# A change to a kernel

A Trainium2 kernel in raw Bass. Each change is traced through the code before it is run; then its result is given, and at the end why.

## The inputs

From the reference program:

~~~python
D_MODEL = 1024
BATCH = 1
SEQ = 2048
DEPTH = 1
N_META = 16
MLA_HEADS = 4
QK_NOPE_DIM = 128
QK_ROPE_DIM = 64
QK_HEAD_DIM = QK_NOPE_DIM + QK_ROPE_DIM
V_HEAD_DIM = 128
Q_LORA_RANK = 256
KV_LORA_RANK = 256
ROPE_THETA = 10000.0
Q_BLOCK = 128
DN_HEADS = 4
DN_HEAD_DIM = 128
DN_WIDTH = DN_HEADS * DN_HEAD_DIM
DN_CONV_WIDTH = 4
DN_CHUNK = 64
MIX_WIDTH = MLA_HEADS * V_HEAD_DIM + DN_WIDTH
IN_COLS = Q_LORA_RANK + KV_LORA_RANK + QK_ROPE_DIM + 3 * DN_WIDTH + DN_WIDTH + 2 * DN_HEADS
D_FF = 2816
FFN_CONV_WIDTH = 3
NORM_EPS = 1e-6
kernel_name = "hymba_mla_gdn_convglu_layer"
_drawn_inputs = setup_inputs
def setup_inputs(seed: int = 0) -> dict:
    key = jax.random.key(seed)
    ks = jax.random.split(key, 26)
    f32 = jnp.float32
    nrm = lambda k, shape, scale: jax.random.normal(k, shape, f32) * scale
    gain = lambda k, shape: 1.0 + 0.02 * jax.random.normal(k, shape, f32)
    Ld = DEPTH
    dt = jnp.exp(jax.random.uniform(ks[14], (Ld, DN_HEADS), f32, math.log(1e-3), math.log(1e-1)))
    return {
        "x": nrm(ks[0], (BATCH, SEQ, D_MODEL), 1.0),
        "meta_tokens": nrm(ks[1], (N_META, D_MODEL), 1.0),
        "attn_norm_w": gain(ks[2], (Ld, D_MODEL)),
        "w_in": nrm(ks[3], (Ld, D_MODEL, IN_COLS), D_MODEL ** -0.5),
        "q_a_norm_w": gain(ks[4], (Ld, Q_LORA_RANK)),
        "w_q_b": nrm(ks[5], (Ld, Q_LORA_RANK, MLA_HEADS * QK_HEAD_DIM), Q_LORA_RANK ** -0.5),
        "kv_a_norm_w": gain(ks[6], (Ld, KV_LORA_RANK)),
        "w_kv_b": nrm(ks[7], (Ld, KV_LORA_RANK, MLA_HEADS * (QK_NOPE_DIM + V_HEAD_DIM)), KV_LORA_RANK ** -0.5),
        "q_norm_w": gain(ks[8], (Ld, QK_HEAD_DIM)),
        "k_norm_w": gain(ks[9], (Ld, QK_HEAD_DIM)),
        "mla_out_norm_w": gain(ks[10], (Ld, V_HEAD_DIM)),
        "dn_conv_w": nrm(ks[11], (Ld, DN_CONV_WIDTH, 3 * DN_WIDTH), DN_CONV_WIDTH ** -0.5),
        "dn_A_log": jnp.log(jax.random.uniform(ks[12], (Ld, DN_HEADS), f32, 1.0, 16.0)),
        "dn_dt_bias": dt + jnp.log(-jnp.expm1(-dt)),
        "dn_out_norm_w": gain(ks[13], (Ld, DN_HEAD_DIM)),
        "w_out": nrm(ks[15], (Ld, MIX_WIDTH, D_MODEL), MIX_WIDTH ** -0.5),
        "ffn_norm_w": gain(ks[16], (Ld, D_MODEL)),
        "w_gate": nrm(ks[17], (Ld, D_MODEL, D_FF), D_MODEL ** -0.5),
        "w_up": nrm(ks[18], (Ld, D_MODEL, D_FF), D_MODEL ** -0.5),
        "ffn_conv_w": nrm(ks[19], (Ld, FFN_CONV_WIDTH, D_FF), FFN_CONV_WIDTH ** -0.5),
        "ffn_conv_b": nrm(ks[20], (Ld, D_FF), 0.01),
        "w_down": nrm(ks[21], (Ld, D_FF, D_MODEL), D_FF ** -0.5),
    }
def setup_inputs(seed=0):
    import zlib
    import numpy as np
    out = dict(_drawn_inputs(seed))
    spreads = {}
    factors = {'q_a_norm_w': 4.972,
     'kv_a_norm_w': 2.909,
     'q_norm_w': 4.541,
     'k_norm_w': 4.69,
     'mla_out_norm_w': 11.256,
     'dn_out_norm_w': 21.721,
     'ffn_norm_w': 4.694,
     'ffn_conv_b': 27.318}
    for name, (base, spread) in spreads.items():
        noise = np.random.default_rng([zlib.crc32(name.encode()), seed]).standard_normal(out[name].shape)
        drawn = base * np.exp(spread * noise) if base else spread * noise
        out[name] = __import__('jax').numpy.asarray(drawn.astype(out[name].dtype))
    for name, factor in factors.items():
        out[name] = (out[name] * factor).astype(out[name].dtype)
    return out
~~~

## The kernel

This version passes the check below. Parts that the changes do not touch are left out, as marked.

~~~python
from contextlib import ExitStack
import numpy as np
import concourse.bass as bass
from concourse import mybir
F32 = mybir.dt.float32
F32R = mybir.dt.float32r
ALU = mybir.AluOpType
ACT = mybir.ActivationFunctionType
AX = mybir.AxisListType
P = 128
SEQ = 2048
N_META = 16
L = N_META + SEQ
TILES = -(-L // P)
LP = TILES * P
D = 1024
KD = D // P
HEADS = 4
NOPE, ROPE, VD = 128, 64, 128
QK = NOPE + ROPE
HALF = ROPE // 2
LORA = 256
DNW = 512
CHUNK = 64
DN_PAD = (-N_META) % CHUNK
CHUNKS = (DN_PAD + L) // CHUNK
# ... lines 27 to 30 left out
TOKW = 2 * LORA + DNW + ROPE + 2 * HEADS
# ... lines 32 to 37 left out
    def step(t, nxt, prev):
        if nxt is not None and front:
            front(*nxt)
        if mid:
            mid(*t)
        if prev is not None and back:
            back(*prev)
# ... lines 45 to 73 left out
class Room:
    def __init__(self, nc, ctx, stage):
        self.nc, self.ctx, self.stage = nc, ctx, stage
    def sb(self, name, shape, dt=F32):
        return self.ctx.enter_context(self.nc.sbuf_tensor(f"{self.stage}_{name}", shape, dt))
    def ps(self, name, shape, dt=F32):
        return self.ctx.enter_context(self.nc.psum_tensor(f"{self.stage}_{name}", shape, dt))
    def sem(self, name):
        return self.nc.alloc_semaphore(f"{self.stage}_{name}")
    def sems(self, name, n=2):
        return [self.sem(f"{name}{i}") for i in range(n)]
def f(ap):
    return ap.bitcast(F32)
def make_identity(pool, ident, made):
    pool.memset(ident[:, :], 0.0).then_inc(made, 1)
    pool.wait_ge(made, 1)
    pool.affine_select(out=ident[:, :], in_=ident[:, :], compare_op=ALU.not_equal, fill=1.0, base=0,
                       pattern=[[-1, P]], channel_multiplier=1).then_inc(made, 1)
def stage_project(nc, A, S):
    with ExitStack() as ctx:
# ... lines 94 to 98 left out
        ident = r.sb("ident", [P, P])
# ... lines 100 to 104 left out
        tok = [r.sb(f"tok{i}", [P, TOKW]) for i in range(2)]
        junk = r.sb("junk", [P, D])
        ss = [r.sb(f"ss{i}", [P, 4]) for i in range(2)]
        pT = r.ps("pT", [P, KD, P])
        pP = [r.ps(f"pP{i}", [P, 3, 512]) for i in range(2)]
        w_loaded, w_half, w_ready = r.sems("w_loaded"), r.sem("w_half"), r.sem("w_ready")
        consts, id_made, head_loaded = r.sem("consts"), r.sem("id_made"), r.sem("head_loaded")
        x_loaded, x_sum, x_root, x_inv = r.sems("x_loaded"), r.sems("x_sum"), r.sems("x_root"), r.sems("x_inv")
        xn_ready, turned, hi_ready, u_ready = r.sems("xn_ready"), r.sems("turned"), r.sems("hi_ready"), r.sem("u_ready")
        projected, tok_ready = r.sems("projected"), r.sems("tok_ready")
        u_stored, tok_stored = r.sems("u_stored"), r.sems("tok_stored")
        block = ctx.enter_context(nc.Block())
        @block.sync
        def _(sp):
            sp.dma_start(gain[:, :], A["attn_norm_w"][0:1, :].to_broadcast([P, D])).then_inc(consts, 16)
            def load(t, s, u):
                sp.wait_ge(xn_ready[s], u)
                if isinstance(t, int) and t == 0:
                    sp.dma_start(xt[0][0:N_META, :], A["meta_tokens"]).then_inc(head_loaded, 16)
                    sp.dma_start(xt[0][N_META:P, :], A["x"][0, 0:P - N_META, :]).then_inc(x_loaded[0], 16)
                elif isinstance(t, int) and t == TILES - 1:
                    sp.dma_start(xt[s][0:L % P, :], A["x"][0, SEQ - L % P:SEQ, :]).then_inc(x_loaded[s], 16)
                else:
                    sp.dma_start(xt[s][:, :], A["x"][0, bass.ds(t * P - N_META, P), :]).then_inc(x_loaded[s], 16)
# ... lines 129 to 145 left out
        def _(pool):
            make_identity(pool, ident, id_made)
            def store(t, s, u):
                cols = bass.ds(t * P, P)
                pool.wait_ge(u_ready, t + 1)
                pool.dma_start(S["uT"][0, :, :, cols], f(u_hi[s][:, :, :])).then_inc(u_stored[s], 16)
                pool.dma_start(S["uT"][1, :, :, cols], f(u_lo[s][:, :, :])).then_inc(u_stored[s], 16)
                pool.wait_ge(tok_ready[s], u + 1)
                pool.dma_start(S["tok"][cols, :], tok[s][:, :]).then_inc(tok_stored[s], 16)
            tiles(pool, TILES, None, store)
            for s in range(2):
                pool.wait_ge(u_stored[s], 32 * ((TILES + 1 - s) // 2))
                pool.wait_ge(tok_stored[s], 16 * ((TILES + 1 - s) // 2))
        @block.scalar
        def _(act):
# ... lines 161 to 163 left out
            def front(t, s, u):
# ... lines 165 to 170 left out
                act.activation(ss[s][:, 1:2], ss[s][:, 0:1], ACT.Sqrt, bias=eps[:, :],
                               scale=1.0 / D).then_inc(x_root[s], 1)
# ... lines 173 to 227 left out
def stage_qkv(nc, A, S):
    with ExitStack() as ctx:
# ... lines 230 to 234 left out
        ident = r.sb("ident", [P, P])
# ... lines 236 to 267 left out
        consts, id_made, w_loaded = r.sem("consts"), r.sem("id_made"), r.sem("w_loaded")
        w_half, w_ready = r.sem("w_half"), r.sem("w_ready")
        trig_loaded, kg_ready = r.sems("trig_loaded"), r.sems("kg_ready")
        loaded, lat_sum, lat_root, lat_inv = r.sems("loaded"), r.sems("lat_sum"), r.sems("lat_root"), r.sems("lat_inv")
        latn_ready, lat_turned, l_hi_ready, l_ready = r.sems("latn_ready"), r.sems("lat_turned"), r.sems("l_hi_ready"), r.sems("l_ready")
        multiplied, q_out, kv_out = r.sems("multiplied"), r.sems("q_out"), r.sems("kv_out")
        squares, sums, sums_all, roots, inverses = r.sems("squares"), r.sems("sums"), r.sems("sums_all"), r.sems("roots"), r.sems("inverses")
        scaled, pool_step, q_rotated, k_turned, k_rotated = r.sems("scaled"), r.sem("pool_step"), r.sems("q_rotated"), r.sems("k_turned"), r.sems("k_rotated")
        turned, qx_ready, kx_ready, stored, v_stored = r.sems("turned"), r.sems("qx_ready"), r.sems("kx_ready"), r.sems("stored"), r.sems("v_stored")
        block = ctx.enter_context(nc.Block())
        @block.sync
        def _(sp):
# ... lines 280 to 287 left out
            def load(t, s, u):
                rows = bass.ds(t * P, P)
                sp.wait_ge(latn_ready[s], u)
                sp.wait_ge(kg_ready[s], u)
                sp.wait_ge(w_loaded, 32)
                sp.dma_start(lat[s][:, :], S["tok"][rows, 0:2 * LORA]).then_inc(loaded[s], 16)
                sp.dma_start(kpe[s][:, :], S["tok"][rows, 2 * LORA + DNW:2 * LORA + DNW + ROPE]).then_inc(loaded[s], 16)
# ... lines 295 to 298 left out
            def store(t, s, u):
                cols = bass.ds(t * P, P)
                sp.wait_ge(qx_ready[s], u + 1)
                sp.wait_ge(kx_ready[s], u + 1)
                sp.wait_ge(w_loaded, 32)
                for x, to in ((qx, S["qT"]), (kx, S["kT"])):
                    sp.dma_start(to[:, 0:NOPE, cols].rearrange("h d t -> d h t"), x[s][:, 0:4, :]).then_inc(stored[s], 16)
                    for odd in range(2):
                        rows = slice(odd * ROPE, odd * ROPE + ROPE)
                        heads = to.rearrange("(g o) d t -> o g d t", o=2)[odd]
                        sp.dma_start(heads[:, NOPE:QK, cols].rearrange("g d t -> d g t"),
                                     x[s][rows, 4:6, :]).then_inc(stored[s], 16)
# ... lines 311 to 321 left out
                def step(ins):
                    n[0] += 1
                    ins.then_inc(pool_step, 1)
# ... lines 325 to 349 left out
        def _(act):
# ... lines 351 to 353 left out
            def latents(t, s, u):
# ... lines 355 to 362 left out
                act.activation(st[s][:, 2:4], st[s][:, 0:2], ACT.Sqrt, bias=eps[:, :],
                               scale=1.0 / LORA).then_inc(lat_root[s], 1)
# ... lines 365 to 380 left out
            def head_roots(t, s, u):
                act.wait_ge(sums_all[s], u + 1)
                act.activation(hs[s][:, 1, :], hs[s][:, 0, :], ACT.Sqrt, bias=eps[:, :],
                               scale=1.0 / QK).then_inc(roots[s], 1)
# ... lines 385 to 391 left out
        def _(dve):
# ... lines 393 to 406 left out
            def rotary_key(t, s, u):
                dve.wait_ge(loaded[s], 32 * (u + 1))
                dve.wait_ge(k_turned[s], u)
                dve.tensor_tensor(kg[s][:, :], kpe[s][:, :], rope_gain[:, 1, :], ALU.mult).then_inc(kg_ready[s], 1)
            def latents_lo(t, s, u):
                dve.wait_ge(l_hi_ready[s], u + 1)
                dve.tensor_tensor(l_lo[s][:, :, :], pL[:, :, :], f(l_hi[s][:, :, :]), ALU.subtract).then_inc(l_ready[s], 1)
            def heads(t, s, u):
# ... lines 415 to 417 left out
                dve.tensor_reduce(hs[s][:, 0, 4:8], junk_k[:, :, :], AX.X, ALU.add).then_inc(sums[s], 1)
                dve.wait_ge(sums[s], u + 1)
                dve.tensor_scalar(hs[s][:, 0, 4:8], hs[s][:, 0, 4:8], st[s][:, 6:7], None, ALU.add).then_inc(sums_all[s], 1)
            def scale(t, s, u):
                dve.wait_ge(roots[s], u + 1)
                dve.reciprocal(hs[s][:, 2, :], hs[s][:, 1, :]).then_inc(inverses[s], 1)
                dve.wait_ge(inverses[s], u + 1)
                dve.wait_ge(turned[s], u)
# ... lines 426 to 430 left out
            def out(t, s, u):
                dve.wait_ge(qx_ready[s], u + 1)
                dve.wait_ge(stored[s], 96 * u)
# ... lines 434 to 437 left out
        def _(pe):
            pe.wait_ge(id_made, 2)
# ... lines 440 to 457 left out
            def out(t, s, u):
# ... lines 459 to 461 left out
                for h in range(HEADS):
                    pe.transpose(pX[:, 0, h, :], qn[s][:, h, 0:NOPE], ident[:, :])
                    pe.transpose(pX[:, 1, h, :], kn[s][:, h, :], ident[:, :])
                for g in range(2):
                    pe.transpose(pX[:, 2, g, :], qrope[s][:, 2 * g:2 * g + 2, :].rearrange("p h d -> p (h d)"), ident[:, :])
                    m = pe.transpose(pX[:, 2, 2 + g, :], krope[s][:, 2 * g:2 * g + 2, :].rearrange("p h d -> p (h d)"),
                                     ident[:, :])
                m.then_inc(turned[s], 1)
            steps(pe, TILES, (0, heads), (1, latents), (-1, out))
def plain(n, *parts):
    first, last = min(o for o, _ in parts), max(o for o, _ in parts)
    for t in range(-last, n - first):
# ... lines 474 to 479 stand in the diff
        MT, TAPS = 3 * DNW // P, 4
        NG, CG = 2, 3
        N = L // (NG * CG)
        YW = DT * P
        TURNED = 2 * DNW // P
        u_hi = r.sb("u_hi", [P, KD, L], F32R)
        u_lo = r.sb("u_lo", [P, KD, L], F32R)
# ... lines 487 to 489 left out
        ident = r.sb("ident", [P, P])
        taps_in = r.sb("taps_in", [TAPS * MT, P])
        taps = r.sb("taps", [P, TAPS * MT])
        raw = r.sb("raw", [P, TAPS - 1 + L])
        y = [r.sb(f"y{i}", [P, YW]) for i in range(2)]
        ob = r.sb("ob", [P, DT, P])
        pG = [r.ps(f"pG{i}", [P, CG, 512]) for i in range(NG)]
        pT = [r.ps(f"pT{i}", [P, 4, P]) for i in range(2)]
        consts, id_made, taps_turned, zeroed = r.sem("consts"), r.sem("id_made"), r.sem("taps_turned"), r.sem("zeroed")
        taps_ready, u_loaded = r.sem("taps_ready"), r.sems("u_loaded", 2 * NG)
        w_loaded, w_half, w_ready = r.sems("w_loaded"), r.sems("w_half"), r.sems("w_ready")
# ... lines 501 to 506 stand in the diff
        def column(t):
            return (t + DNW // P) % MT
        def turns_of(t):
# ... lines 510 to 512 left out
        block = ctx.enter_context(nc.Block())
        @block.sync
        def _(sp):
            sp.dma_start(taps_in[:, :], A["dn_conv_w"][0].rearrange("j (m p) -> (j m) p", p=P)).then_inc(consts, 16)
            def load(t, s, u):
                sp.wait_ge(w_ready[s], u)
                sp.wait_ge(consts, 16)
                at = C_QKV + column(t) * P
                sp.dma_start(w_raw[s][:, :, :], A["w_in"][0].rearrange("(k p) n -> p k n", p=P)[
                    :, :, at:at + P]).then_inc(w_loaded[s], 16)
                if t == 0:
                    for g in range(NG):
                        part = slice(g * CG * N, (g + 1) * CG * N)
                        for n, u_part in enumerate((u_hi, u_lo)):
                            for k in range(KD):
                                sp.dma_start(f(u_part[:, k, part]), S["uT"][n, :, k, part]).then_inc(u_loaded[2 * g + n], 16)
            def store(t, s, u):
                if column(t) < TURNED:
                    sp.wait_ge(active[s], u + 1)
                    sp.dma_start(S["yT"][(column(t) + HEADS) % (2 * HEADS)], y[s][:, :]).then_inc(y_stored[s], 16)
                if t < TURNED:
                    sp.wait_ge(out_act, ACT_QUADS * (t + 1))
                    sp.dma_start(S["dtok"][:, t * P:t * P + P].rearrange("(j p) d -> p j d", p=P), ob[:, :, :]).then_inc(stored, 16)
            plain(MT, (1, load), (-1, store))
            sp.wait_ge(stored, 16 * TURNED)
            for s in range(2):
                sp.wait_ge(y_stored[s], y_stores_of(MT + s))
        @block.gpsimd
        def _(pool):
            make_identity(pool, ident, id_made)
            pool.memset(raw[:, 0:TAPS - 1], 0.0).then_inc(zeroed, 1)
# ... lines 544 to 556 stand in the diff
                        act.wait_ge(convolved[1 - s], u + s)
                    o = TAPS - 1 + g * CG * N
                    act.activation(raw[:, o:o + CG * N].rearrange("p (c n) -> p c n", c=CG),
                                   pG[g][:, :, 0:N], ACT.Copy).then_inc(raw_out[g], 1)
            def silu(t, s, u):
                act.wait_ge(convolved[s], u + 1)
                act.activation(y[s][:, DN_PAD:DN_PAD + L], y[s][:, DN_PAD:DN_PAD + L], ACT.Silu).then_inc(active[s], 1)
            def copy(t, s, u):
                if t >= TURNED:
                    return
                if t:
                    act.wait_ge(stored, 16 * t)
                for q, blocks in QUADS[0::2]:
                    act.wait_ge(turned[s], turns_of(t) + q + 1)
                    if q == NQ - 1:
                        act.wait_ge(out_dve, DVE_QUADS * (t + 1))
# ... lines 573 to 578 stand in the diff
            dve.tensor_copy(taps[:, :], pT[0][:, 0, 0:TAPS * MT]).then_inc(taps_ready, 1)
            dve.wait_ge(taps_ready, 1)
            dve.wait_ge(zeroed, 5)
            def split(t, s, u):
# ... lines 583 to 588 stand in the diff
                    dve.wait_ge(turned[s], turns_of(t))
                if y_stores_of(t):
                    dve.wait_ge(y_stored[s], y_stores_of(t))
                acc = y[s][:, DN_PAD:DN_PAD + L]
                for j in range(TAPS):
                    tap = taps[:, j * MT + column(t):j * MT + column(t) + 1]
                    if j == 0:
                        dve.tensor_scalar(acc, raw[:, 0:L], tap, None, ALU.mult).then_inc(conv_step, 1)
                    else:
                        dve.wait_ge(conv_step, (TAPS - 1) * t + j)
                        m = dve.scalar_tensor_tensor(out=acc, in0=raw[:, j:j + L], scalar=tap, in1=acc,
                                                     op0=ALU.mult, op1=ALU.add)
                        m.then_inc(conv_step if j < TAPS - 1 else convolved[s], 1)
            def out(t, s, u):
                if t >= TURNED:
                    return
                if t:
                    dve.wait_ge(stored, 16 * t)
                for q, blocks in QUADS[1::2]:
                    dve.wait_ge(turned[s], turns_of(t) + q + 1)
                    dve.tensor_copy(ob[:, int(blocks[0]):int(blocks[-1]) + 1, :], pT[q % 2][:, 0:len(blocks), :]).then_inc(out_dve, 1)
            plain(MT, (1, split), (-1, out), (0, convolve))
        @block.tensor
        def _(pe):
# ... lines 613 to 618 stand in the diff
                    if t:
                        pe.wait_ge(raw_out[g], t)
# ... lines 621 to 629 left out
            def turn(t, s, u):
                if t >= TURNED:
                    return
# ... lines 633 to 638 stand in the diff
                            pe.wait_ge(out_act, ACT_QUADS * t + q // 2)
                    elif DVE_QUADS * t + q // 2:
                        pe.wait_ge(out_dve, DVE_QUADS * t + q // 2)
                    for n, j in enumerate(map(int, blocks)):
                        m = pe.transpose(pT[q % 2][:, n, :], y[s][:, j * P:j * P + P], ident[:, :])
                    m.then_inc(turned[s], 1)
# ... lines 645 to 647 left out
DT = -(-CHUNKS // 2)
UNITS = 4
NC = 2 * DT
GLB, NGC, ED, BETA = range(4)
KINDS = 4
# ... lines 653 to 808 stand in the diff
        UH = UNITS * C2
        STEPS = LEVELS - 1
        square_mask = [r.sb(f"square_mask{i}", [P, P]) for i in range(LEVELS + 1)]
        square_off = [r.sb(f"square_off{i}", [P, P]) for i in range(2)]
        level_of = [r.sb(f"level{i}", [P, C2]) for i in range(LEVELS)]
        ident = r.sb("ident", [P, C2])
        off = [r.sb(f"off{i}", [P, C2]) for i in range(2)]
        eps = r.sb("eps", [P, 1])
        q_log = r.sb("q_log", [P, 1])
        ones = r.sb("ones", [P, 1])
        sc = r.sb("sc", [P, KINDS, NC, 2])
        egl = r.sb("egl", [P, NC, 2, 2])
        kqT = [r.sb(f"kqT{i}", [P, 2 * HEADS, P]) for i in range(2)]
        kv = [r.sb(f"kv{i}", [P, 2, 4, P]) for i in range(2)]
        grow = [r.sb(f"grow{i}", [P, UNITS, C2]) for i in range(2)]
        gall = [r.sb(f"gall{i}", [P, UNITS, P]) for i in range(2)]
        sqk = r.sb("sqk", [P, UNITS, P])
        sqq = r.sb("sqq", [P, 2, HEADS, C2])
# ... lines 827 to 832 left out
        offs = [r.sb(f"offs{i}", [P, 2, UNITS, C2]) for i in range(2)]
        dec = r.sb("dec", [P, 2, UNITS, C2])
# ... lines 835 to 850 left out
        pB = r.ps("pB", [P, 512])
# ... lines 852 to 858 left out
        consts, pool_step, masks, cleared = r.sem("consts"), r.sem("pool_step"), r.sem("masks"), r.sem("cleared")
        loaded, squared, qn_done, sums, logs, roots = (
            r.sems(x) for x in ("loaded", "squared", "qn_done", "sums", "logs", "roots"))
# ... lines 862 to 868 left out
        ws, v_ready, ks, s_ready, o_done, o_out, stored = (
            r.sems(x) for x in ("ws", "v_ready", "ks", "s_ready", "o_done", "o_out", "stored"))
        block = ctx.enter_context(nc.Block())
        @block.sync
        def _(sp):
            sp.dma_start(sc[:, :, :, :], S["sc"]).then_inc(consts, 16)
            sp.dma_start(egl[:, :, :, :], S["egl"]).then_inc(consts, 16)
            def load(t, s, u):
# ... lines 877 to 891 left out
            def store(c):
                def run(t, s, u):
                    sp.wait_ge(o_out[c], t + 1)
                    sp.wait_ge(consts, 32)
                    rows = S["o_dn"][bass.ds(t * P + c * CHUNK, CHUNK), :].rearrange("t (g h d) -> h t g d", h=2, d=P)
                    for hh in range(2):
                        sp.dma_start(rows[hh], osb[c][HALVES[hh], :, :]).then_inc(stored[c], 16)
                return run
# ... lines 900 to 903 left out
        def _(pool):
            n = [0]
            def step(ins):
                n[0] += 1
                ins.then_inc(pool_step, 1)
            def settle():
                pool.wait_ge(pool_step, n[0])
            def keep(ap, pattern, base, mult, op, fill):
                settle()
                step(pool.affine_select(out=ap, in_=ap, compare_op=op, fill=fill, base=base, pattern=pattern,
                                        channel_multiplier=mult))
# ... lines 915 to 969 left out
            def scale(t, s, u):
# ... lines 971 to 999 left out
        def _(act):
# ... lines 1001 to 1032 left out
            def turned(t, s, u):
# ... lines 1034 to 1062 left out
        def _(dve):
# ... lines 1064 to 1077 left out
            def attention(t, s, u):
# ... lines 1079 to 1122 left out
        def _(pe):
# ... lines 1124 to 1134 left out
            def products(t, s, u):
                pe.wait_ge(loaded[s], 128 * (u + 1))
                pe.wait_ge(qk_ready[1 - s], u + s)
                for c in range(2):
                    cols = slice(c * CHUNK, c * CHUNK + CHUNK)
                    for gg in range(2):
                        for hh in range(2):
                            m = pe.matmul(pK[HALVES[hh], 2 * c + gg, :, :], kqT[s][:, 2 * gg + hh, cols],
                                          kqT[s][:, 2 * gg + hh::HEADS, cols], start=True, stop=True)
                m.then_inc(kk[s], 1)
# ... lines 1145 to 1241 left out
def stage_attention(nc, A, S):
    with ExitStack() as ctx:
        r = Room(nc, ctx, "at")
        QB = 4
        GW = QB * P
        GROUPS = SEQ // GW
# ... lines 1248 to 1251 left out
        NPS, NPT, NPX = 3, 3, 3
# ... lines 1253 to 1271 left out
        def finished(n, m):
            return [PIECES[ORDER[n + 1][1]][k][0] for k in issued(n, m) if PIECES[ORDER[n + 1][1]][k][4]]
# ... lines 1274 to 1317 left out
        rows = [[r.sb(f"row{i}_{j}", [P, WIDEST[i] - P * (QB - 1 - j)]) for j in range(QB)] for i in range(2)]
# ... lines 1319 to 1324 left out
        ident = r.sb("ident", [P, P])
        mask = r.sb("mask", [P, P])
        pS = [r.ps(f"pS{i}", [P, 512]) for i in range(NPS)]
        pT = [r.ps(f"pT{i}", [P, QB, P]) for i in range(NPT)]
        pO = [r.ps(f"pO{i}", [P, GW]) for i in range(2)]
        id_made, mask_made, m_loaded = r.sem("id_made"), r.sem("mask_made"), r.sem("m_loaded")
        vm_clear = r.sem("vm_clear")
        vm_half, vm_ready, meta_pe, meta_dve, meta_act = (r.sem(x) for x in ("vm_half", "vm_ready", "meta_pe", "meta_dve", "meta_act"))
        loaded = {what: r.sems(f"{what}_loaded", GROUPS) for what in ("k", "kr", "v")}
# ... lines 1334 to 1338 left out
        stored = r.sems("stored")
        block = ctx.enter_context(nc.Block())
# ... lines 1341 to 1671 left out
def stage_out(nc, A, S):
    with ExitStack() as ctx:
# ... lines 1674 to 1681 left out
        ident = r.sb("ident", [P, P])
# ... lines 1683 to 1700 left out
        pT = r.ps("pT", [P, KD, P])
# ... lines 1702 to 1704 left out
        consts, id_made, eps_set, head_loaded = r.sem("consts"), r.sem("id_made"), r.sem("eps_set"), r.sem("head_loaded")
# ... lines 1706 to 1708 left out
        turned, m_half, m_ready = r.sems("turned"), r.sems("m_half"), r.sems("m_ready")
# ... lines 1710 to 1713 left out
        block = ctx.enter_context(nc.Block())
        @block.sync
        def _(sp):
            def load(t, s, u):
                rows = slice(0, P)
                mla, dn = bass.ds(t * P, P), bass.ds(t * P + DN_PAD, P)
                if isinstance(t, int) and t == TILES - 1:
                    rows, mla, dn = slice(0, REST), slice(t * P, L), slice(t * P + DN_PAD, L + DN_PAD)
                sp.wait_ge(mixed[s], u)
                sp.wait_ge(id_made, 2)
                sp.dma_start(y[s][rows, 0:HEADS, :], S["o_mla"][mla, :].rearrange("t (h d) -> t h d", d=P)).then_inc(y_loaded[s], 16)
                sp.dma_start(y[s][rows, HEADS:, :], S["o_dn"][dn, :].rearrange("t (h d) -> t h d", d=P)).then_inc(y_loaded[s], 16)
                sp.dma_start(z[s][rows, :], S["tok"][mla, 2 * LORA:2 * LORA + DNW]).then_inc(z_loaded[s], 16)
                if isinstance(t, int) and t == 1:
                    weights(range(4))
            def weights(rows):
                for k in rows:
                    if k >= 4:
                        sp.wait_ge(w_ready, k - 3)
                    sp.dma_start(w_raw[k % 4][:, :], A["w_out"][0, k * P:k * P + P, :]).then_inc(w_loaded[k % 4], 16)
            def more_weights(t, s, u):
                if isinstance(t, int) and t == 0:
                    weights(range(4, KD))
            steps(sp, TILES, (2, load), (0, more_weights))
        @block.gpsimd
        def _(pool):
# ... lines 1740 to 1764 left out
            def store(t, s, u):
                cols = bass.ds(t * P, P)
                pool.wait_ge(u_ready[s], u + 1)
                pool.dma_start(S["u2T"][0, :, :, cols], f(u_hi[s][:, :, :])).then_inc(u_stored[s], 16)
                pool.dma_start(S["u2T"][1, :, :, cols], f(u_lo[s][:, :, :])).then_inc(u_stored[s], 16)
# ... lines 1770 to 1820 left out
        def _(dve):
# ... lines 1822 to 1837 left out
            def scale(t, s, u):
# ... lines 1839 to 1892 left out
def stage_ffn(nc, A, S):
    with ExitStack() as ctx:
# ... lines 1895 to 1911 left out
        ident = r.sb("ident", [P, P])
# ... lines 1913 to 1925 left out
        consts, id_made, taps_turned, taps_ready, head_ready = (
# ... lines 1927 to 1932 left out
        res_loaded, y_ready, stored = r.sem("res_loaded"), r.sem("y_ready"), r.sem("stored")
# ... lines 1934 to 1936 left out
            def step(t, s, u, prev):
                if split:
                    split(*((t + 1, 1 - s, w0 + u + s)))
                if mid:
                    mid(t, s, c0 + u)
                if prev is not None and back:
                    back(*prev)
# ... lines 1944 to 1962 left out
        block = ctx.enter_context(nc.Block())
        @block.sync
        def _(sp):
# ... lines 1966 to 1969 left out
            def load(b, n, s, u):
# ... lines 1971 to 2042 left out
        def _(dve):
# ... lines 2044 to 2052 left out
            def run(b):
                def conv(t, s, c):
# ... lines 2055 to 2059 left out
                    for j in range(HALO):
                        dve.wait_ge(conv_step, n + j + 1)
                        dve.scalar_tensor_tensor(out=acc[s][:, :], in0=gb[s][:, j:j + B], scalar=tap[j], in1=acc[s][:, :],
                                                 op0=ALU.mult, op1=ALU.add).then_inc(conv_step if j < HALO - 1 else convolved[s], 1)
                def glu(t, s, c):
# ... lines 2065 to 2070 left out
                    dve.tensor_tensor(g_lo[:, one, :].rearrange("p a n -> p (a n)"), g[s][:, :],
                                      f(g_hi[:, one, :].rearrange("p a n -> p (a n)")), ALU.subtract).then_inc(g_ready[s], 1)
                def down(j):
                    if j % HS == HS - 1:
# ... lines 2075 to 2077 left out
                        for t in range(TT):
                            dve.tensor_tensor(yb[:, t, :], pD[t][:, :], yb[:, t, :], ALU.add).then_inc(y_ready, 1)
# ... lines 2080 to 2082 left out
        def _(pe):
            pe.wait_ge(id_made, 2)
            pe.wait_ge(consts, 64)
            n = (TAPS + 1) * FT
            pe.transpose(pG[0][:, 0:n], taps_in[:, :], ident[0:n, 0:n]).then_inc(taps_turned, 1)
            pe.wait_ge(taps_ready, 1)
            pe.wait_ge(head_ready, 1)
            def run(b):
                w0 = b * USES
                def gate_up(t, s, c):
# ... lines 2093 to 2096 left out
                    for i, (bank, free, done) in enumerate(((pG, gate_out, gate_done), (pU, g_made, unit_done))):
                        pe.wait_ge(free[s], c)
                        for k in range(KD):
                            o = i * D + k * P
                            for n_pass, (a, x) in enumerate(((w_hi, u_hi), (w_hi, u_lo), (w_lo, u_hi))):
                                m = pe.matmul(bank[s][:, :], a[s][:, o:o + P], x[:, k, :],
# ... lines 2103 to 2126 left out
            all_blocks(pe, run)
def build(nc, A, S, only=None):
    for name, stage in STAGES:
# ... lines 2130 to 2137 stand in the diff
    "o_mla": (LP, 512), "dtok": (DT * P, 2 * DNW), "yT": (2 * HEADS, P, DT * P),
    "gcr": (NC * 2, P), "egl": (P, NC, 2, 2), "sc": (P, KINDS, NC, 2), "o_dn": (DT * P, DNW),
    "h2": (LP, D), "u2T": (2, P, KD, LP),
}
_INS = ["x", "meta_tokens", "attn_norm_w", "w_in", "q_a_norm_w", "w_q_b", "kv_a_norm_w", "w_kv_b", "q_norm_w",
        "k_norm_w", "mla_out_norm_w", "dn_conv_w", "dn_A_log", "dn_dt_bias", "dn_out_norm_w", "w_out", "ffn_norm_w",
# ... lines 2144 to 2148 left out
def declare(nc, arrays):
    A = {name: nc.dram_tensor(f"in_{name}", arrays[f"in_{name}"].shape, F32, kind="ExternalInput").ap()
         for name in _INS + ["rope"]}
    A["out"] = nc.dram_tensor("out", (1, SEQ, D), F32, kind="ExternalOutput").ap()
    S = {name: nc.dram_tensor(f"scr_{name}", shape, F32, kind="Internal").ap() for name, shape in SCRATCH.items()}
# ... lines 2154 to 2163 left out
~~~

## The check

Each version is built for the chip and then run in the instruction-level simulator with its race detector on. The run must end, and the outputs must be finite and agree with the reference within bounds. A version can fail by a data race, a semaphore race, a deadlock, NaN or inf, wrong values, a read of memory that it has not written, or a refusal by the build. The simulator fills memory that was never written with NaN and refuses most reads of bytes that still belong to an earlier tile. The race detector takes semaphore waits and drains, with what follows from them, as order. Queue order serves between TensorE's matmuls and transposes, except in the row-tile case below; on another engine it does not order a compute instruction's write after an earlier compute instruction's read, whatever the distance. It also counts as data races, when nothing orders them, two engines on one PSUM bank and 32-partition quadrant, reads included; two matmuls from different row tiles of one tiling mode into one bank and quadrant; and two Pool instructions in which different Q7 cores both read or both write the same 16 partitions, the cores being counted from each operand's start partition. A wait on an engine's compute instruction covers its earlier compute instructions. Most reads of SBUF or PSUM bytes last written under another tensor's name are refused, padding included.

## Change 1, to the kernel above

~~~diff
--- before.py
+++ after.py
@@ -474,6 +474,151 @@
         for o, part in parts:
             if 0 <= t + o < n:
                 part(t + o, (t + o) % 2, (t + o) // 2)
+def gates(nc, ctx, A, S, bank, ident, id_made):
+    r = Room(nc, ctx, "gt")
+    W = NC * 2
+    tri = r.sb("tri", [P, P])
+    same = r.sb("same", [P, P])
+    only = [r.sb(f"only{i}", [P, P]) for i in range(2)]
+    ones = r.sb("ones", [P, 1])
+    ab = r.sb("ab", [P, NC, 2 * HEADS])
+    bias = r.sb("bias", [P, HEADS])
+    a_log = r.sb("a_log", [P, HEADS])
+    a_exp = r.sb("a_exp", [P, HEADS])
+    x = r.sb("x", [P, NC, 2 * HEADS])
+    xabs = r.sb("xabs", [P, NC, 2 * HEADS])
+    e1 = r.sb("e1", [P, NC, 2 * HEADS])
+    l1 = r.sb("l1", [P, NC, 2 * HEADS])
+    sp_ = r.sb("softplus", [P, NC, 2 * HEADS])
+    g4 = r.sb("g4", [P, NC, HEADS])
+    eb = r.sb("eb", [P, NC, HEADS])
+    eb1 = r.sb("eb1", [P, NC, HEADS])
+    beta4 = r.sb("beta4", [P, NC, HEADS])
+    g = r.sb("g", [P, NC, 2])
+    gc = r.sb("gc", [P, NC, 2])
+    gl = r.sb("gl", [P, NC, 2])
+    gd = r.sb("gd", [P, NC, 2])
+    egl = r.sb("egl", [P, NC, 2, 2])
+    sc = r.sb("sc", [P, KINDS, NC, 2])
+    gct = r.sb("gct", [W, P])
+    pA, pB, pC = bank[:, 0:2 * W], bank[:, 2 * W:4 * W], bank[:, 4 * W:4 * W + P]
+    pool_step, cleared, masks, loaded = r.sem("pool_step"), r.sem("cleared"), r.sem("masks"), r.sem("loaded")
+    chain_v, chain_a = r.sem("chain_v"), r.sem("chain_a")
+    sums, turned, stored = r.sem("sums"), r.sem("turned"), r.sem("stored")
+    def load(act):
+        assert DN_PAD + N_META == CHUNK
+        act.wait_ge(cleared, 1)
+        rows = S["tok"][:, TOKW - 2 * HEADS:TOKW]
+        for hh in range(2):
+            act.dma_start(ab[hh * C2:hh * C2 + C2, 1:CHUNKS, :],
+                          rows[N_META:L, :].rearrange("(c i) e -> i c e", i=CHUNK)).then_inc(loaded, 16)
+            act.dma_start(ab[hh * C2 + DN_PAD:hh * C2 + C2, 0, :], rows[0:N_META, :]).then_inc(loaded, 16)
+        act.dma_start(bias[:, :], A["dn_dt_bias"][0:1, :].to_broadcast([P, HEADS])).then_inc(loaded, 16)
+        act.dma_start(a_log[:, :], A["dn_A_log"][0:1, :].to_broadcast([P, HEADS])).then_inc(loaded, 16)
+    def store(act):
+        act.wait_ge(chain_a, 7)
+        act.wait_ge(chain_v, 12)
+        act.dma_start(S["gcr"], gct[:, :]).then_inc(stored, 16)
+        act.dma_start(S["egl"], egl[:, :, :, :]).then_inc(stored, 16)
+        act.dma_start(S["sc"], sc[:, :, :, :]).then_inc(stored, 16)
+    def finished(act):
+        act.wait_ge(stored, 48)
+    def masks_made(pool):
+        n = [0]
+        def step(ins):
+            n[0] += 1
+            ins.then_inc(pool_step, 1)
+        def keep(ap, pattern, base, mult, fill=0.0, op=ALU.is_ge):
+            pool.wait_ge(pool_step, n[0])
+            step(pool.affine_select(out=ap, in_=ap, compare_op=op, fill=fill, base=base, pattern=pattern,
+                                    channel_multiplier=mult))
+        step(pool.memset(ab[:, :, :], 0.0))
+        pool.wait_ge(pool_step, 1)
+        pool.memset(ones[:, :], 1.0).then_inc(cleared, 1)
+        for m in (tri, same, *only):
+            step(pool.memset(m[:, :], 1.0))
+        keep(only[0][:, :], [[0, P]], C2 - 1, -1)
+        keep(only[1][:, :], [[0, P]], -C2, 1)
+        keep(tri[:, :], [[1, P]], 0, -1)
+        for m in (tri, same):
+            keep(m[:, :], [[-C2, 2], [0, C2]], 0, 1)
+        keep(same[:, :], [[C2, 2], [0, C2]], C2 - 1, -1)
+        pool.wait_ge(pool_step, n[0])
+        pool.memset(g[:, :, :], 0.0).then_inc(masks, 1)
+    def tables(act):
+        act.preload_act_table_set("natural_log_exp_and_others")
+    def scalars(act):
+        act.wait_ge(chain_v, 1)
+        act.activation(xabs[:, :, :], x[:, :, :], ACT.Abs).then_inc(chain_a, 1)
+        act.wait_ge(chain_a, 1)
+        act.activation(e1[:, :, :], xabs[:, :, :], ACT.Exp, scale=-1.0).then_inc(chain_a, 1)
+        act.wait_ge(chain_a, 2)
+        act.wait_ge(cleared, 1)
+        act.activation(l1[:, :, :], e1[:, :, :], ACT.Ln, bias=ones[:, :])
+        act.activation(eb[:, :, :], ab[:, :, HEADS:], ACT.Exp, scale=-1.0)
+        act.activation(a_exp[:, :], a_log[:, :], ACT.Exp).then_inc(chain_a, 1)
+        act.wait_ge(sums, 1)
+        act.activation(gc[:, :, :].rearrange("p c g -> p (c g)"), pA[:, 0:W], ACT.Copy).then_inc(chain_a, 1)
+        act.activation(gl[:, :, :].rearrange("p c g -> p (c g)"), pA[:, W:2 * W], ACT.Copy)
+        for hh in range(2):
+            o = act.activation(egl[:, :, :, hh].rearrange("p c g -> p (c g)"), pB[:, hh * W:(hh + 1) * W], ACT.Exp)
+        o.then_inc(chain_a, 1)
+        act.wait_ge(chain_v, 9)
+        act.activation(sc[:, ED, :, :], gd[:, :, :], ACT.Exp).then_inc(chain_a, 1)
+        act.wait_ge(turned, 1)
+        act.activation(gct[:, :], pC[0:W, :], ACT.Copy).then_inc(chain_a, 1)
+    def vectors(dve):
+        n = [0]
+        def step(ins, wait=True):
+            n[0] += 1
+            ins.then_inc(chain_v, 1)
+            if wait:
+                dve.wait_ge(chain_v, n[0])
+        dve.wait_ge(loaded, 96)
+        dve.tensor_scalar(x[:, :, HEADS:], ab[:, :, HEADS:], -1.0, None, ALU.mult)
+        step(dve.tensor_tensor(x[:, :, 0:HEADS], ab[:, :, 0:HEADS],
+                               bias[:, :].unsqueeze(1).to_broadcast([P, NC, HEADS]), ALU.add))
+        dve.wait_ge(chain_a, 3)
+        step(dve.scalar_tensor_tensor(out=sp_[:, :, :], in0=x[:, :, :], scalar=0.0, in1=l1[:, :, :],
+                                      op0=ALU.max, op1=ALU.add))
+        step(dve.tensor_tensor(g4[:, :, :], sp_[:, :, 0:HEADS],
+                               a_exp[:, :].unsqueeze(1).to_broadcast([P, NC, HEADS]), ALU.mult))
+        step(dve.tensor_scalar(eb1[:, :, :], eb[:, :, :], 1.0, None, ALU.add))
+        step(dve.reciprocal(beta4[:, :, :], eb1[:, :, :]))
+        dve.wait_ge(masks, 1)
+        for hh in range(2):
+            rows = HALVES[hh]
+            dve.tensor_scalar(g[rows, 0:CHUNKS, :], g4[rows, 0:CHUNKS, hh::2], -1.0, None, ALU.mult)
+            o = dve.tensor_copy(sc[rows, BETA, :, :], beta4[rows, :, hh::2])
+        step(o)
+        for hh in range(2):
+            o = dve.memset(g[hh * C2:hh * C2 + 32, 0, :], 0.0)
+        step(o)
+        for hh in range(2):
+            o = dve.memset(g[hh * C2 + 32:hh * C2 + DN_PAD, 0, :], 0.0)
+        step(o)
+        dve.wait_ge(chain_a, 5)
+        step(dve.tensor_tensor(gd[:, :, :], gl[:, :, :], gc[:, :, :], ALU.subtract))
+        for hh in range(2):
+            rows = HALVES[hh]
+            o = dve.tensor_tensor(sc[rows, GLB, :, :], gc[rows, :, :], sp_[rows, :, HEADS + hh::2], ALU.subtract)
+        step(o)
+        step(dve.tensor_scalar(sc[:, NGC, :, :], gc[:, :, :], -1.0, Q_LOG, ALU.mult, ALU.add))
+        dve.wait_ge(chain_a, 6)
+        step(dve.tensor_copy(g4[:, 0, 0:1], sc[:, ED, 0, 0:1]))
+    def products(pe):
+        pe.wait_ge(chain_v, 8)
+        pe.wait_ge(id_made, 2)
+        gf = g[:, :, :].rearrange("p c g -> p (c g)")
+        pe.matmul(pA[:, 0:W], tri[:, :], gf, start=True, stop=True)
+        pe.matmul(pA[:, W:2 * W], same[:, :], gf, start=True, stop=True)
+        pe.matmul(pB[:, 0:W], only[0][:, :], gf, start=True, stop=True)
+        pe.matmul(pB[:, W:2 * W], only[1][:, :], gf, start=True, stop=True).then_inc(sums, 1)
+        pe.wait_ge(chain_a, 5)
+        pe.transpose(pC[0:W, :], gc[:, :, :].rearrange("p c g -> p (c g)"), ident[:, :]).then_inc(turned, 1)
+    def bank_free(pe):
+        pe.wait_ge(chain_a, 7)
+    return load, tables, masks_made, scalars, vectors, products, store, finished, bank_free
 def stage_conv(nc, A, S):
     with ExitStack() as ctx:
         r = Room(nc, ctx, "cv")
@@ -501,6 +646,8 @@
         product, raw_out, conv_step = r.sems("product"), r.sems("raw_out", NG), r.sem("conv_step")
         convolved, active, turned = r.sems("convolved"), r.sems("active"), r.sems("turned")
         out_act, out_dve, stored, y_stored = r.sem("out_act"), r.sem("out_dve"), r.sem("stored"), r.sems("y_stored")
+        (gates_load, gates_tables, gates_masks, gates_scalars, gates_vectors, gates_products, gates_store, gates_finished,
+         gates_bank_free) = gates(nc, ctx, A, S, pT[1][:, :, :].rearrange("p q n -> p (q n)"), ident, id_made)
         QUADS = [(q, list(b)) for q, b in enumerate(np.array_split(np.arange(DT), -(-DT // 4)))]
         NQ = len(QUADS)
         ACT_QUADS, DVE_QUADS = (NQ + 1) // 2, NQ // 2
@@ -544,13 +691,19 @@
             for s in range(2):
                 pool.memset(y[s][:, 0:DN_PAD], 0.0).then_inc(zeroed, 1)
                 pool.memset(y[s][:, DN_PAD + L:YW], 0.0).then_inc(zeroed, 1)
+            gates_masks(pool)
         @block.scalar
         def _(act):
+            gates_load(act)
+            gates_tables(act)
             def split(t, s, u):
                 act.wait_ge(w_loaded[s], 16 * (u + 1))
                 act.wait_ge(product[s], NG * u)
                 act.activation(w_hi[s][:, :, :], w_raw[s][:, :, :], ACT.Copy).then_inc(w_half[s], 1)
             def out(t, s, u):
+                if t == 0:
+                    gates_scalars(act)
+                    gates_store(act)
                 for g in range(NG):
                     act.wait_ge(product[s], NG * u + g + 1)
                     if t:
@@ -573,6 +726,7 @@
                     act.activation(ob[:, int(blocks[0]):int(blocks[-1]) + 1, :], pT[q % 2][:, 0:len(blocks), :],
                                    ACT.Copy).then_inc(out_act, 1)
             plain(MT, (1, split), (-1, silu), (0, out), (-1, copy))
+            gates_finished(act)
         @block.vector
         def _(dve):
             dve.wait_ge(taps_turned, 1)
@@ -583,6 +737,8 @@
                 dve.wait_ge(w_half[s], u + 1)
                 dve.tensor_tensor(w_lo[s][:, :, :], w_raw[s][:, :, :], f(w_hi[s][:, :, :]), ALU.subtract).then_inc(w_ready[s], 1)
             def convolve(t, s, u):
+                if t == 0:
+                    gates_vectors(dve)
                 for g in range(NG):
                     dve.wait_ge(raw_out[g], t + 1)
                 if turns_of(t):
@@ -613,6 +769,7 @@
             pe.wait_ge(id_made, 2)
             pe.wait_ge(consts, 16)
             pe.transpose(pT[0][:, 0, 0:TAPS * MT], taps_in[:, :], ident[0:TAPS * MT, 0:TAPS * MT]).then_inc(taps_turned, 1)
+            gates_products(pe)
             def multiply(t, s, u):
                 pe.wait_ge(w_ready[s], u + 1)
                 for g in range(NG):
@@ -633,6 +790,7 @@
                 pe.wait_ge(active[s], u + 1)
                 if t == 0:
                     pe.wait_ge(taps_ready, 1)
+                    gates_bank_free(pe)
                 for q, blocks in QUADS:
                     if q % 2 == 0:
                         if ACT_QUADS * t + q // 2:
@@ -653,156 +811,6 @@
 C2 = P // 2
 HALVES = (slice(0, C2), slice(C2, P))
 Q_LOG = -0.5 * float(np.log(P))
-def stage_gates(nc, A, S):
-    with ExitStack() as ctx:
-        r = Room(nc, ctx, "gt")
-        W = NC * 2
-        ident = r.sb("ident", [P, P])
-        tri = r.sb("tri", [P, P])
-        same = r.sb("same", [P, P])
-        only = [r.sb(f"only{i}", [P, P]) for i in range(2)]
-        ones = r.sb("ones", [P, 1])
-        ab = r.sb("ab", [P, NC, 2 * HEADS])
-        bias = r.sb("bias", [P, HEADS])
-        a_log = r.sb("a_log", [P, HEADS])
-        a_exp = r.sb("a_exp", [P, HEADS])
-        x = r.sb("x", [P, NC, 2 * HEADS])
-        xabs = r.sb("xabs", [P, NC, 2 * HEADS])
-        e1 = r.sb("e1", [P, NC, 2 * HEADS])
-        l1 = r.sb("l1", [P, NC, 2 * HEADS])
-        sp_ = r.sb("softplus", [P, NC, 2 * HEADS])
-        g4 = r.sb("g4", [P, NC, HEADS])
-        eb = r.sb("eb", [P, NC, HEADS])
-        eb1 = r.sb("eb1", [P, NC, HEADS])
-        beta4 = r.sb("beta4", [P, NC, HEADS])
-        g = r.sb("g", [P, NC, 2])
-        gc = r.sb("gc", [P, NC, 2])
-        gl = r.sb("gl", [P, NC, 2])
-        gd = r.sb("gd", [P, NC, 2])
-        egl = r.sb("egl", [P, NC, 2, 2])
-        sc = r.sb("sc", [P, KINDS, NC, 2])
-        gct = r.sb("gct", [W, P])
-        pA = r.ps("pA", [P, 512])
-        pB = r.ps("pB", [P, 512])
-        pC = r.ps("pC", [P, 512])
-        pool_step, cleared, masks, loaded = r.sem("pool_step"), r.sem("cleared"), r.sem("masks"), r.sem("loaded")
-        chain_v, chain_a = r.sem("chain_v"), r.sem("chain_a")
-        sums, turned, stored = r.sem("sums"), r.sem("turned"), r.sem("stored")
-        block = ctx.enter_context(nc.Block())
-        @block.sync
-        def _(sp):
-            assert DN_PAD + N_META == CHUNK
-            sp.wait_ge(cleared, 1)
-            rows = S["tok"][:, TOKW - 2 * HEADS:TOKW]
-            for hh in range(2):
-                sp.dma_start(ab[hh * C2:hh * C2 + C2, 1:CHUNKS, :],
-                             rows[N_META:L, :].rearrange("(c i) e -> i c e", i=CHUNK)).then_inc(loaded, 16)
-                sp.dma_start(ab[hh * C2 + DN_PAD:hh * C2 + C2, 0, :], rows[0:N_META, :]).then_inc(loaded, 16)
-            sp.dma_start(bias[:, :], A["dn_dt_bias"][0:1, :].to_broadcast([P, HEADS])).then_inc(loaded, 16)
-            sp.dma_start(a_log[:, :], A["dn_A_log"][0:1, :].to_broadcast([P, HEADS])).then_inc(loaded, 16)
-            sp.wait_ge(chain_a, 7)
-            sp.wait_ge(chain_v, 12)
-            sp.dma_start(S["gcr"], gct[:, :]).then_inc(stored, 16)
-            sp.dma_start(S["egl"], egl[:, :, :, :]).then_inc(stored, 16)
-            sp.dma_start(S["sc"], sc[:, :, :, :]).then_inc(stored, 16)
-            sp.wait_ge(stored, 48)
-        @block.gpsimd
-        def _(pool):
-            n = [0]
-            def step(ins):
-                n[0] += 1
-                ins.then_inc(pool_step, 1)
-            def keep(ap, pattern, base, mult, fill=0.0, op=ALU.is_ge):
-                pool.wait_ge(pool_step, n[0])
-                step(pool.affine_select(out=ap, in_=ap, compare_op=op, fill=fill, base=base, pattern=pattern,
-                                        channel_multiplier=mult))
-            step(pool.memset(ab[:, :, :], 0.0))
-            pool.wait_ge(pool_step, 1)
-            pool.memset(ones[:, :], 1.0).then_inc(cleared, 1)
-            for m in (tri, same, *only):
-                step(pool.memset(m[:, :], 1.0))
-            keep(only[0][:, :], [[0, P]], C2 - 1, -1)
-            keep(only[1][:, :], [[0, P]], -C2, 1)
-            keep(tri[:, :], [[1, P]], 0, -1)
-            for m in (tri, same):
-                keep(m[:, :], [[-C2, 2], [0, C2]], 0, 1)
-            keep(same[:, :], [[C2, 2], [0, C2]], C2 - 1, -1)
-            step(pool.memset(ident[:, :], 0.0))
-            keep(ident[:, :], [[-1, P]], 0, 1, 1.0, ALU.not_equal)
-            pool.wait_ge(pool_step, n[0])
-            pool.memset(g[:, :, :], 0.0).then_inc(masks, 1)
-        @block.scalar
-        def _(act):
-            act.preload_act_table_set("natural_log_exp_and_others")
-            act.wait_ge(chain_v, 1)
-            act.activation(xabs[:, :, :], x[:, :, :], ACT.Abs).then_inc(chain_a, 1)
-            act.wait_ge(chain_a, 1)
-            act.activation(e1[:, :, :], xabs[:, :, :], ACT.Exp, scale=-1.0).then_inc(chain_a, 1)
-            act.wait_ge(chain_a, 2)
-            act.wait_ge(cleared, 1)
-            act.activation(l1[:, :, :], e1[:, :, :], ACT.Ln, bias=ones[:, :])
-            act.activation(eb[:, :, :], ab[:, :, HEADS:], ACT.Exp, scale=-1.0)
-            act.activation(a_exp[:, :], a_log[:, :], ACT.Exp).then_inc(chain_a, 1)
-            act.wait_ge(sums, 1)
-            act.activation(gc[:, :, :].rearrange("p c g -> p (c g)"), pA[:, 0:W], ACT.Copy).then_inc(chain_a, 1)
-            act.activation(gl[:, :, :].rearrange("p c g -> p (c g)"), pA[:, W:2 * W], ACT.Copy)
-            for hh in range(2):
-                o = act.activation(egl[:, :, :, hh].rearrange("p c g -> p (c g)"), pB[:, hh * W:(hh + 1) * W], ACT.Exp)
-            o.then_inc(chain_a, 1)
-            act.wait_ge(chain_v, 9)
-            act.activation(sc[:, ED, :, :], gd[:, :, :], ACT.Exp).then_inc(chain_a, 1)
-            act.wait_ge(turned, 1)
-            act.activation(gct[:, :], pC[0:W, 0:P], ACT.Copy).then_inc(chain_a, 1)
-        @block.vector
-        def _(dve):
-            n = [0]
-            def step(ins, wait=True):
-                n[0] += 1
-                ins.then_inc(chain_v, 1)
-                if wait:
-                    dve.wait_ge(chain_v, n[0])
-            dve.wait_ge(loaded, 96)
-            dve.tensor_scalar(x[:, :, HEADS:], ab[:, :, HEADS:], -1.0, None, ALU.mult)
-            step(dve.tensor_tensor(x[:, :, 0:HEADS], ab[:, :, 0:HEADS],
-                                   bias[:, :].unsqueeze(1).to_broadcast([P, NC, HEADS]), ALU.add))
-            dve.wait_ge(chain_a, 3)
-            step(dve.scalar_tensor_tensor(out=sp_[:, :, :], in0=x[:, :, :], scalar=0.0, in1=l1[:, :, :],
-                                          op0=ALU.max, op1=ALU.add))
-            step(dve.tensor_tensor(g4[:, :, :], sp_[:, :, 0:HEADS],
-                                   a_exp[:, :].unsqueeze(1).to_broadcast([P, NC, HEADS]), ALU.mult))
-            step(dve.tensor_scalar(eb1[:, :, :], eb[:, :, :], 1.0, None, ALU.add))
-            step(dve.reciprocal(beta4[:, :, :], eb1[:, :, :]))
-            dve.wait_ge(masks, 1)
-            for hh in range(2):
-                rows = HALVES[hh]
-                dve.tensor_scalar(g[rows, 0:CHUNKS, :], g4[rows, 0:CHUNKS, hh::2], -1.0, None, ALU.mult)
-                o = dve.tensor_copy(sc[rows, BETA, :, :], beta4[rows, :, hh::2])
-            step(o)
-            for hh in range(2):
-                o = dve.memset(g[hh * C2:hh * C2 + 32, 0, :], 0.0)
-            step(o)
-            for hh in range(2):
-                o = dve.memset(g[hh * C2 + 32:hh * C2 + DN_PAD, 0, :], 0.0)
-            step(o)
-            dve.wait_ge(chain_a, 5)
-            step(dve.tensor_tensor(gd[:, :, :], gl[:, :, :], gc[:, :, :], ALU.subtract))
-            for hh in range(2):
-                rows = HALVES[hh]
-                o = dve.tensor_tensor(sc[rows, GLB, :, :], gc[rows, :, :], sp_[rows, :, HEADS + hh::2], ALU.subtract)
-            step(o)
-            step(dve.tensor_scalar(sc[:, NGC, :, :], gc[:, :, :], -1.0, Q_LOG, ALU.mult, ALU.add))
-            dve.wait_ge(chain_a, 6)
-            step(dve.tensor_copy(g4[:, 0, 0:1], sc[:, ED, 0, 0:1]))
-        @block.tensor
-        def _(pe):
-            pe.wait_ge(chain_v, 8)
-            gf = g[:, :, :].rearrange("p c g -> p (c g)")
-            pe.matmul(pA[:, 0:W], tri[:, :], gf, start=True, stop=True)
-            pe.matmul(pA[:, W:2 * W], same[:, :], gf, start=True, stop=True)
-            pe.matmul(pB[:, 0:W], only[0][:, :], gf, start=True, stop=True)
-            pe.matmul(pB[:, W:2 * W], only[1][:, :], gf, start=True, stop=True).then_inc(sums, 1)
-            pe.wait_ge(chain_a, 4)
-            pe.transpose(pC[0:W, 0:P], gc[:, :, :].rearrange("p c g -> p (c g)"), ident[:, :]).then_inc(turned, 1)
 def stage_delta(nc, A, S):
     with ExitStack() as ctx:
         r = Room(nc, ctx, "dn")
@@ -2130,8 +2138,7 @@
         if only is None or name in only:
             with nc.cleanup_on_exit():
                 stage(nc, A, S)
-STAGES = [("project", stage_project), ("qkv", stage_qkv), ("conv", stage_conv), ("gates", stage_gates),
-          ("delta", stage_delta), ("attention", stage_attention),
+STAGES = [("project", stage_project), ("qkv", stage_qkv), ("conv", stage_conv), ("delta", stage_delta), ("attention", stage_attention),
           ("out", stage_out), ("ffn", stage_ffn)]
 SCRATCH = {
     "uT": (2, P, KD, LP), "tok": (LP, TOKW), "qT": (HEADS, QK, LP), "kT": (HEADS, QK, LP), "v": (HEADS, LP, VD),
~~~

### Trace

1. The hunks in order.
   - H1 adds `gates(...)`. It has the `gt` SBUF tensors and semaphores, no PSUM of its own, and `pA, pB, pC` cut from a passed `bank`. It returns nine closures.
   - H2 calls it in `stage_conv` with `pT[1]`, `ident` and `id_made`.
   - H3 appends the masks to the Pool program. ACT gets load and tables first, and scalars and store at `out(0)`.
   - H4 puts `gates_finished` at ACT's end.
   - H5 puts `gates_vectors` in `convolve(0)` on DVE.
   - H6 puts `gates_products` on PE after the taps transpose.
   - H7 puts `gates_bank_free` in `turn(0)`.
   - H8 removes `stage_gates` with its own ident and three PSUM tensors.
   - H9 drops "gates" from STAGES.

2. Constants: L = 2064, TILES = 17, DN_PAD = 48, CHUNKS = 2112/64 = 33, DT = 17, NC = 34, W = 68. `pT[1]` is [128, 4, 128] fp32, 512 words, one bank. pA takes words 0–135, pB 136–271 and pC 272–399. All fit, and no matmul crosses a bank. PSUM of the stage stays 2×3 + 2 = 8 banks.

3. The unpack order is load, tables, masks, scalars, vectors, products, store, finished, bank_free. The return reads `load, tables, masks_made, scalars, vectors, products, store, finished, bank_free`, so the two agree. `C2`, `HALVES`, `Q_LOG` and `KINDS` are module names set before any call. The call comes before `nc.Block()` is entered.

4. SBUF per partition.
   - Conv: u_hi and u_lo 2×66048 = 132096; ident 512; taps_in 512; taps 192; raw 2067×4 = 8268; y 2×8704 = 17408; ob 8704. Lines 487–489 are unseen. The uses `w_raw[s]`, `w_hi[s]`, `w_lo[s]` over KD×128 words with s in {0,1} imply 6×4096 = 24576. Sum 192268.
   - Gates: masks 2048; ones, bias and two a_log-sized tensors 52; six of 1088 = 6528; four of 544 = 2176; four of 272 = 1088; egl 544; sc 1088; gct 512. Sum 14036.
   - Total 206304. The SBUF page of the Trainium skill gives 224 − 16, about 208 KiB usable. That leaves about 6,500, and padding of a few small tensors stays far below it.

5. Pool. `step(pool.memset(ab...))`, wait for 1, then `cleared` rises with the ones memset. Four memsets make pool_step 5. Each `keep` waits for n[0] first, so every affine_select follows the previous write. The ident pair is gone, but n[0] is counted, not fixed. The last wait precedes the g memset that raises `masks`. All operands start at partition 0, so no two Q7 cores meet on one partition group. No Pool wait depends on another engine.

6. ACT load. `act.wait_ge(cleared, 1)` comes after the ab memset has finished. Four ab DMAs, bias and a_log give 6×16 = 96, matching `dve.wait_ge(loaded, 96)`, which is the full sum. Chunks 1–32 take 2048 rows, and chunk 0 takes 16 rows at partitions 48–63 and 112–127. Chunk 33 and the pad keep the memset zero. S["tok"] was written in the project stage, whose Pool program waits on `tok_stored` in full. DMA from ACT is a legal HWDGE issue.

7. Can the new waits close a cycle?
   - DVE: taps copy, `zeroed` 5 (1 + 4 memsets), split(0) at t = −1, split(1) at t = 0, then convolve(0) with the gates. split(1) needs w_half[1].
   - ACT gives w_half[1] in split(1) at t = 0, since `plain` lists (1, split) ahead of (0, out). Its own waits are w_loaded[1] 16 and product[1] ≥ 0.
   - SP load(1) waits on w_ready[1] ≥ 0 and consts only.
   - PE issues the taps transpose before `gates_products`, so DVE's `taps_turned` wait is met.
   - No product of PE's multiply is needed before DVE and ACT reach the gates. No cycle so far.

8. The handshake by numbers. DVE makes chain_v 1 (x). ACT makes chain_a 1, 2, 3 (xabs, e1, a_exp covering l1 and eb). DVE makes 2 (softplus), 3 (g4), 4 (eb1), 5 (beta4), 6 (g, BETA), 7 and 8 (memsets). PE waits for 8, does four matmuls, sums 1. ACT makes 4 (gc) and 5 (gl, egl). DVE waits for 5 and makes 9 (gd), 10, 11. ACT waits for 9 and makes 6 (ED). PE waits for chain_a 5 and raises turned; ACT makes 7. DVE waits for 6 and makes 12. The store waits for 7 and 12 and gets both. DVE then waits for raw_out, for which PE has gone on to multiply and ACT to its copies.

9. Is the shared bank touched by two engines at once? Formerly pA and pC were different banks, so the transpose needed only chain_a 4. Now the wait is `pe.wait_ge(chain_a, 5)`, and 5 sits on the last pB read, covering the gl read between. ACT's pA reads follow `sums`, which is on the fourth matmul. ACT's pC read follows `turned`. DVE reads gc and gl from SBUF, never this bank.

10. First ordinary use of the bank: in `turn(0)`, q = 1 has `DVE_QUADS * t + q // 2` = 0, hence no wait in the old code. `gates_bank_free(pe)` waits for chain_a 7, the gct copy, ahead of the loop. Later trips use out_dve as before. pT[0], which holds the taps until `taps_ready`, is another bank.

11. Written bits. Each matmul into the bank starts and stops by itself on disjoint columns. The PSUM page states that a first matmul clears bits, not data, so the earlier sums survive later starts. Nothing accumulates. The same tensor name covers all the bytes, and turn's reads cover only columns its transposes wrote.

12. Masks and ident on PE. PE waits for chain_v 8; DVE waited for `masks` before step 6, and Pool waited for pool_step before raising it, so tri, same and only are finished. ident is the full [P, P] fp32 tensor, with id_made at 2. The transpose output is [68, 128], matching `gct`.

13. DVE and ACT neighbours. Dependent gate reads each have a chain wait between them. The two half writes to g are followed by waits before the memsets, and memset starts at 0, 32, 64, 96 are quadrant starts. The last copy overwrites g4 after chain_v waits covering its readers. ACT writes each gate tensor once. raw and y are not touched by the gates.

14. Activation tables. `preload_act_table_set` now comes before a stage that also uses Silu. The skill says a back-end pass puts a load before each activation that needs one. Silu already ran here with no preload, as the diff's adjoining ACT lines show. The builder's treatment of the preload is the least visible point, with no printed line against it.

15. Outputs. `stored` gets 48 and `gates_finished` waits for all 48, so gcr, egl and sc are in DRAM before delta. The removed block's waits all reappear: cleared, chain 7 and 12, stored 48.

16. Weighing: no order, space or value fault follows from the lines. The riskiest access is PE's transpose into the bank that ACT still reads, closed by `pe.wait_ge(chain_a, 5)`, with `pe.wait_ge(chain_a, 7)` guarding turn(0). The forecast is that the version should pass.

Verdict before the run: it passes the check (chance of passing: 90 in 100).

### Result

The version passed the check.

## Why change 1 passed

A near version failed with a data race:

~~~text
PsumBankConflict: PSUM bank conflict (core 0): PE WRITE(cv_pT1) and the earlier Activation READ(cv_pT1) both use PSUM bank 7, partitions 0-31, and nothing orders them: the earlier instruction is Activation instruction #332 and engine PE is only synchronized with Activation instructions through #329.
Prior Instruction I-2251 : ACT Activation out=[dt.float32@gt_egl_set+1:[[136, 128], [2, 68]]] in=[dt.float32@cv_pT1_set+204:[[512, 128], [1, 68]], 0, 1, 0] func=ActivationFunctionType.Exp  update:S[gt_chain_a]++1
[cut]
~~~

From that version to this one:

~~~diff
--- before.py
+++ after.py
@@ -615,5 +615,5 @@
         pe.matmul(pB[:, 0:W], only[0][:, :], gf, start=True, stop=True)
         pe.matmul(pB[:, W:2 * W], only[1][:, :], gf, start=True, stop=True).then_inc(sums, 1)
-        pe.wait_ge(chain_a, 4)
+        pe.wait_ge(chain_a, 5)
         pe.transpose(pC[0:W, :], gc[:, :, :].rearrange("p c g -> p (c g)"), ident[:, :]).then_inc(turned, 1)
     def bank_free(pe):
~~~

All gate products now share one PSUM bank: `pA, pB, pC` are slices of `pT[1]` (words 0–135, 136–271, 272–399). ACT reads words 0–271 while PE is due to transpose into the rest. `pe.wait_ge(chain_a, 5)` keeps them apart. `pe.wait_ge(chain_a, 5)` does so by its count: increment 4 is on the `gc` copy; 5 is on the second `egl` Exp, after the `gl` copy and both Exp reads, and a wait on a compute instruction covers its engine's earlier compute instructions.

The near version waited for 4. Its message names ACT #332, an Exp reading `cv_pT1_set+204` (136 + 68, the second half of `pB`) and incrementing `gt_chain_a`, while PE was synchronized only through #329. #329 is likely the `gc` copy, followed by the `gl` copy and two Exps. The transpose writes columns disjoint from that read, yet the pair still conflicts: the message and the PSUM page both count by bank and 32-partition quadrant, not by address, and that page calls such a collision a hardware error. In the old `stage_gates`, 4 was enough because `pA`, `pB` and `pC` were separate [P, 512] tensors of one full bank each.

The bank's next use, in `turn(0)`, is held by `pe.wait_ge(chain_a, 7)`, on the `gct` copy that reads `pC`. Dropping that wait is not run.

The trace in hindsight. Step 9 decided the case: it placed increment 5 on the last `pB` read and said why 4 had been enough before. The near run confirms that reasoning. Step 13 has one slip, "ACT writes each gate tensor once": two Exp activations write `egl`, at interleaved, disjoint elements, so no hazard follows. The other numbers recount correctly: 206304 of about 212,800 bytes, `loaded` 96, `chain_v` 12, `chain_a` 7, `stored` 48. Step 4 inferred the weight buffers on left-out lines 487–489, and step 14 left the builder's handling of the table preload open. The pass shows that the stage fits and that the preload is accepted, in the build and the simulator; it does not print the buffers' sizes, and nothing is shown on a chip.

To carry over. When outputs that had separate PSUM banks are packed into one, recheck every wait before a write to that bank: it must cover the other engines' last read of any column in the same bank and quadrant, not only the data dependency.
